# A change to a kernel

A Trainium2 kernel in Tile. Each change is traced through the code before it is run; then its result is given, and at the end why.

## The inputs

From the reference program:

~~~python
D_MODEL = 1024
BATCH = 1
SEQ = 1024
DEPTH = 2
CTX_LEN = 256
GRID_W = 64
ROPE_BASE = 10000.0
NORM_EPS = 1e-6
NEG_INF = -1e30
A_HEADS = 8
A_KV_HEADS = 2
A_HEAD_DIM = 64
A_WIDTH = A_HEADS * A_HEAD_DIM
A_KV_WIDTH = A_KV_HEADS * A_HEAD_DIM
WINDOW = 128
A_BLOCK = 128
B_GROUPS = 8
B_WIDTH = D_MODEL // 2
B_GROUP_DIM = B_WIDTH // B_GROUPS
CHUNK = 128
EVEN_MIX = A_WIDTH + B_WIDTH
EVEN_SPLITS = [A_WIDTH, A_WIDTH + A_KV_WIDTH, A_WIDTH + 2 * A_KV_WIDTH,
               A_WIDTH + 2 * A_KV_WIDTH + B_WIDTH, A_WIDTH + 2 * A_KV_WIDTH + 2 * B_WIDTH]
EVEN_IN = A_WIDTH + 2 * A_KV_WIDTH + 2 * B_WIDTH + EVEN_MIX
C_HEADS = 16
C_NOPE = 64
C_ROPE = 32
C_V = 64
Q_RANK = 256
KV_RANK = 128
C_WIDTH = C_HEADS * C_V
ODD_SPLITS = [Q_RANK, Q_RANK + KV_RANK, Q_RANK + KV_RANK + C_ROPE]
ODD_IN = Q_RANK + KV_RANK + C_ROPE + C_WIDTH
Q_BLOCK = 128
N_EVEN = (DEPTH + 1) // 2
N_ODD = DEPTH // 2
kernel_name = 'hybrid_dit_window_gmlp_mla'
_drawn_inputs = setup_inputs
def setup_inputs(seed: int = 0) -> dict:
    key = jax.random.key(seed)
    ks = jax.random.split(key, 24)
    f32 = jnp.float32
    def nrm(k, shape, s=1.0):
        return jax.random.normal(k, shape, f32) * s
    def w(k, shape, fan_in, g=1.0):
        return nrm(k, shape, g * fan_in ** -0.5)
    def gain(k, shape):
        return 1.0 + nrm(k, shape, 0.05)
    return {
        'x': nrm(ks[0], (BATCH, SEQ, D_MODEL)),
        'c': nrm(ks[1], (BATCH, D_MODEL)),
        'ctx': nrm(ks[2], (BATCH, CTX_LEN, D_MODEL)),
        'c_ctx': nrm(ks[3], (D_MODEL,)),
        'norm_g': gain(ks[4], (DEPTH, D_MODEL)),
        'w_ada': w(ks[5], (DEPTH, D_MODEL, 3 * D_MODEL), D_MODEL, 0.5),
        'b_ada': nrm(ks[6], (DEPTH, 3 * D_MODEL), 0.02),
        'w_in0': w(ks[7], (N_EVEN, D_MODEL, EVEN_IN), D_MODEL),
        'sink0': nrm(ks[8], (N_EVEN, A_HEADS), 0.5),
        'gm_ln_g': gain(ks[9], (N_EVEN, B_WIDTH)),
        'gm_ln_b': nrm(ks[10], (N_EVEN, B_WIDTH), 0.02),
        'gm_ws': w(ks[11], (N_EVEN, B_GROUPS, CHUNK, CHUNK), CHUNK),
        'gm_bs': 1.0 + nrm(ks[12], (N_EVEN, B_GROUPS, CHUNK), 0.02),
        'w_out0': w(ks[13], (N_EVEN, EVEN_MIX, D_MODEL), EVEN_MIX),
        'w_in1': w(ks[14], (N_ODD, D_MODEL, ODD_IN), D_MODEL),
        'q_norm': gain(ks[15], (N_ODD, Q_RANK)),
        'w_qb': w(ks[16], (N_ODD, Q_RANK, C_HEADS * (C_NOPE + C_ROPE)), Q_RANK),
        'kv_norm': gain(ks[17], (N_ODD, KV_RANK)),
        'w_kvb': w(ks[18], (N_ODD, KV_RANK, C_HEADS * (C_NOPE + C_V)), KV_RANK),
        'w_out1': w(ks[19], (N_ODD, C_WIDTH, D_MODEL), C_WIDTH),
        'final_g': gain(ks[20], (D_MODEL,)),
    }
def setup_inputs(seed=0):
    import zlib
    import numpy as np
    out = dict(_drawn_inputs(seed))
    spreads = {}
    factors = {'ctx': 6.076,
     'norm_g': 4.853,
     'b_ada': 4.366,
     'sink0': 8.0,
     'gm_ln_g': 8.0,
     'gm_ln_b': 8.0,
     'gm_bs': 8.0,
     'q_norm': 8.0,
     'w_qb': 3.225,
     'kv_norm': 8.0}
    for name, (base, spread) in spreads.items():
        noise = np.random.default_rng([zlib.crc32(name.encode()), seed]).standard_normal(out[name].shape)
        drawn = base * np.exp(spread * noise) if base else spread * noise
        out[name] = __import__('jax').numpy.asarray(drawn.astype(out[name].dtype))
    for name, factor in factors.items():
        out[name] = (out[name] * factor).astype(out[name].dtype)
    return out
~~~

## The kernel

This version passes the check below. Parts that the changes do not touch are left out, as marked.

~~~python
from contextlib import ExitStack
import concourse.bass as bass
import concourse.tile as tile
from concourse import mybir
from concourse.masks import make_identity
F32 = mybir.dt.float32
F32R = mybir.dt.float32r
BF16 = mybir.dt.bfloat16
AF = mybir.ActivationFunctionType
ALU = mybir.AluOpType
AX = mybir.AxisListType
PSUM = bass.MemoryType.PSUM
DRAM = bass.MemoryType.DRAM
P = 128
D = 1024
KC = D // P
TL = 1024
TC = 256
T = TL + TC
NT = T // P
NTL = TL // P
GROUPS = [(0, 512), (512, 512), (1024, 256)]
EPS = 1e-6
NEG = -1e30
class Kernel:
    def __init__(self, tc, ins, out):
        self.tc = tc
        self.nc = tc.nc
        self.i = ins
        self.out = out
        self.n = 0
    def nm(self, s):
        self.n += 1
        return f"{s}_{self.n}"
    def pool(self, es, name, bufs=1, **kw):
        return es.enter_context(self.tc.tile_pool(name=name, bufs=bufs, **kw))
    def t(self, pool, shape, dt, tag, bufs=None):
        kw = {} if bufs is None else {"bufs": bufs}
        return pool.tile(shape, dt, tag=tag, name=self.nm(tag), **kw)
    def wide(self):
        return self.t(self.ps, [P, 1024], F32, "s", bufs=2)
    def bank(self):
        return self.t(self.ps, [P, 512], F32, "b", bufs=4)
    def hi(self, eng, hi, src):
        nc = self.nc
        if eng == "A":
            nc.scalar.copy(hi, src)
        elif eng == "V":
            nc.vector.tensor_copy(hi, src)
        else:
            nc.gpsimd.tensor_copy(hi, src)
    def lo(self, eng, lo, src, hi):
        e = self.nc.vector if eng == "V" else self.nc.gpsimd
        e.tensor_tensor(lo, src, hi.bitcast(F32), op=ALU.subtract)
    def mm3(self, out, ah, al, bh, bl, start, stop):
        mm = self.nc.tensor.matmul
        mm(out, lhsT=ah, rhs=bh, start=start, stop=False)
        mm(out, lhsT=ah, rhs=bl, start=False, stop=False)
        mm(out, lhsT=al, rhs=bh, start=False, stop=stop)
    def rstd(self, v, n):
        nc = self.nc
        r = self.t(self.small, [P, n], F32, "rs_r", bufs=4)
        w = self.t(self.small, [P, n], F32, "rs_w", bufs=4)
        nc.gpsimd.tensor_tensor(r, v, self.mhalf[:, 0:n], op=ALU.pow)
        nc.vector.tensor_tensor(w, r, r, op=ALU.mult)
        nc.vector.tensor_tensor(w, w, v, op=ALU.mult)
        nc.vector.tensor_scalar(w, w, -0.5, 1.5, op0=ALU.mult, op1=ALU.add)
        nc.vector.tensor_tensor(r, r, w, op=ALU.mult)
        return r
    def rms(self, ss, n, width):
        v = self.t(self.small, [P, n], F32, "rs_v", bufs=4)
        self.nc.vector.tensor_scalar(v, ss, 1.0 / width, EPS, op0=ALU.mult, op1=ALU.add)
        return self.rstd(v, n)
    def raw(self, src, shape):
        r = self.t(self.rawp, [P, D], F32, "raw", bufs=2)
        n = 1
        for s in shape[1:]:
            n *= s
        v = r[:, 0:n]
        if len(shape) == 3:
            v = v.rearrange("p (a b) -> p a b", a=shape[1])
        self.nc.sync.dma_start(v, src)
        return v
    def wblock(self, pool, src, kc=KC, eng=("A", "G")):
        raw = self.raw(src, [P, kc, P])
        step = min(4, kc)
        out = []
        for k in range(0, kc, step):
            h = self.t(pool, [P, step, P], F32R, "w_hi", bufs=3)
            l = self.t(pool, [P, step, P], F32R, "w_lo", bufs=3)
            self.hi(eng[0], h, raw[:, k:k + step])
            self.lo(eng[1], l, raw[:, k:k + step], h)
            out += [(h[:, j], l[:, j]) for j in range(step)]
        return out
    def project(self, w, xh, xl, g0, gn):
        ps = self.bank()[:, 0:gn]
        for _ in self.project_steps(ps, w, xh, xl, g0, gn, len(w)):
            pass
        return ps
    def project_steps(self, ps, w, xh, xl, g0, gn, step):
        for k, (wh, wl) in enumerate(w):
            self.mm3(ps, wh, wl, xh[:, k, g0:g0 + gn], xl[:, k, g0:g0 + gn], k == 0, k == len(w) - 1)
            if k % step == step - 1 and k < len(w) - 1:
                yield
    def silu2(self, out, ps):
        nc = self.nc
        nc.scalar.activation(out, ps, AF.Tanh, scale=0.5)
        nc.vector.scalar_tensor_tensor(out, out, 1.0, ps, op0=ALU.add, op1=ALU.mult)
    def run(self):
        nc = self.nc
        with ExitStack() as es:
            self.cp = cp = self.pool(es, "const")
            self.ps = self.pool(es, "ps", space=PSUM)
            dr = self.pool(es, "dram", space=DRAM)
            self.small = self.pool(es, "small", bufs=2)
            self.rawp = self.pool(es, "raws")
            self.ident = cp.tile([P, P], F32, name="ident")
            make_identity(nc, self.ident)
            self.identb = cp.tile([P, P], BF16, name="identb")
            nc.vector.tensor_copy(self.identb, self.ident)
            self.mhalf = cp.tile([P, 16], F32, name="mhalf")
            nc.vector.memset(self.mhalf, -0.5)
            self.m_prev = cp.tile([P, P], BF16, name="m_prev")
            self.m_next = cp.tile([P, P], BF16, name="m_next")
            for m, s in ((self.m_prev, 1), (self.m_next, -1)):
                nc.gpsimd.memset(m, 0.0)
                nc.gpsimd.affine_select(m, m, pattern=[[s, P]], compare_op=ALU.is_ge, fill=NEG,
                                        base=0, channel_multiplier=-s)
            self.q_d = dr.tile([512, T], F32, name="q_d")
            self.u_d = dr.tile([512, T], F32, name="u_d")
            self.y_d = dr.tile([D, T], F32, name="y_d")
            self.c_d = dr.tile([D, TL], F32, name="c_d")
            self.x1_d = dr.tile([TL, D], F32, name="x1_d")
            self.g1_d = dr.tile([D, TL], F32, name="g1_d")
            self.gate_d = dr.tile([4, 2, 512], F32, name="gate_d")
            self.aT = [cp.tile([P, 2, KC], F32, name=f"aT{l}") for l in range(2)]
            self.sT = [cp.tile([P, 2, KC], F32, name=f"sT{l}") for l in range(2)]
            self.layer0_in()
            self.layer0_out()
            self.layer1_in()
            self.layer1_attention()
            self.layer1_out()
    def ada_setup(self):
        nc, i, cp = self.nc, self.i, self.cp
        cc = cp.tile([P, KC, 2], F32, name="cc")
        nc.sync.dma_start(cc, i["ccT"])
        self.ng = cp.tile([P, 2, KC], F32, name="ng")
        nc.sync.dma_start(self.ng, i["ngT"])
        self.bt = self.wap.tile([P, 3, 512], F32, name="bt", bufs=1)
        nc.sync.dma_start(self.bt, i["bada"])
        self.cs = cp.tile([P, KC, 32], F32, name="cs")
        nc.vector.memset(self.cs, 0.0)
        th = cp.tile([P, KC, 2], F32, name="cth")
        nc.scalar.activation(th, cc, AF.Tanh, scale=0.5)
        nc.vector.tensor_scalar(th, th, 0.5, 0.5, op0=ALU.mult, op1=ALU.add)
        nc.vector.tensor_tensor(self.cs[:, :, 0:2], th, cc, op=ALU.mult)
    def ada_load(self, bank, k):
        nc, i = self.nc, self.i
        wa = self.t(self.wap, [P, 2048], F32, "wa")
        rows = slice(k * P, (k + 1) * P)
        if bank < 2:
            nc.sync.dma_start(wa, i["w_ada"][bank, rows, 0:2048])
        else:
            nc.sync.dma_start(wa.rearrange("p (l c) -> p l c", l=2),
                              i["w_ada"][:, rows, 2048:3072].rearrange("l p c -> p l c"))
        return wa
    def ada_mm(self, k, wa, ps):
        for g in range(4):
            self.nc.tensor.matmul(ps[32 * g:32 * g + 32, 0:512], lhsT=self.cs[:, k, :],
                                  rhs=wa[:, g * 512:(g + 1) * 512], start=k == 0, stop=k == KC - 1)
    def ada_end(self, bank, ps):
        nc = self.nc
        at = self.t(self.wap, [P, 512], F32, "at", bufs=1)
        nc.vector.tensor_tensor(at, ps[:, 0:512], self.bt[:, bank], op=ALU.add)
        if bank == 2:
            for g in range(4):
                nc.sync.dma_start(self.gate_d[g], at[32 * g:32 * g + 2, :])
            return
        tp = self.bank()
        for j in range(4):
            nc.tensor.transpose(tp[:, j * P:(j + 1) * P], at[:, j * P:(j + 1) * P], self.ident)
        ad = self.t(self.wap, [P, 4, 4, 2], F32, "ad", bufs=1)
        nc.vector.tensor_copy(ad, tp.rearrange("p (j g q) -> p j g q", j=4, g=4)[:, :, :, 0:2])
        for r in range(2):
            v = lambda a: a.rearrange("p (g j) -> p g j", g=2)
            w = lambda s: ad[:, :, s:s + 2, r].rearrange("p j g -> p g j")
            nc.vector.scalar_tensor_tensor(v(self.aT[bank][:, r]), w(2), 1.0, v(self.ng[:, bank]),
                                           op0=ALU.add, op1=ALU.mult)
            nc.vector.tensor_copy(v(self.sT[bank][:, r]), w(0))
    def gate_tile(self, pool, layer, r):
        g = self.t(pool, [P, 2, 512], F32, "gate_bc", bufs=1)
        for h in range(2):
            self.nc.sync.dma_start(g[:, h], self.gate_d[2 * layer + h, r].partition_broadcast(P))
        return g
    def layer0_in(self):
        nc, i = self.nc, self.i
        es_h = ExitStack()
        hp = self.pool(es_h, "hT0")
        hh = hp.tile([P, KC, T], F32R, name="h0h")
        hl = hp.tile([P, KC, T], F32R, name="h0l")
        wp = self.pool(es_h, "w0")
        es_a = ExitStack()
        self.wap = self.pool(es_a, "wa", bufs=3)
        self.es_at = ExitStack()
        kp = self.pool(self.es_at, "kv0", side="right")
        self.vt = kp.tile([P, NT, P], F32, name="vt")
        self.kk = [[kp.tile([P, T], F32R, name=f"k{a}{b}") for a in "hl"] for b in range(2)]
        es_p = ExitStack()
        xp = self.pool(es_p, "xp", bufs=4, side="right")
        self.ada_setup()
        def load(g0, gn):
            xs = []
            for j in range(gn // P):
                x = self.t(xp, [P, D], F32, "x", bufs=6)
                nc.sync.dma_start(x, i["xs"][g0 + j * P:g0 + (j + 1) * P, :])
                xs.append(x)
            return xs
        def norm(xs):
            n = len(xs)
            ss = self.t(self.small, [P, 4], F32, "ss")
            for j, x in enumerate(xs):
                junk = self.t(xp, [P, D], BF16, "junk", bufs=1)
                nc.scalar.activation(junk, x, AF.Square, accum_out=ss[:, j:j + 1])
            r = self.rms(ss[:, 0:n], n, D)
            for j in range(n):
                nc.vector.tensor_scalar_mul(xs[j], xs[j], r[:, j:j + 1])
        def flip(xs, c, tp):
            for j, x in enumerate(xs):
                nc.tensor.transpose(tp[:, j * P:(j + 1) * P], x[:, c * P:(c + 1) * P], self.ident)
            return tp
        def modulate(g0, gn, c, tp):
            rr = 0 if g0 < TL else 1
            hf = self.t(xp, [P, 512], F32, "hf", bufs=3)
            nc.scalar.activation(hf[:, :gn], tp[:, :gn], AF.Identity,
                                 bias=self.sT[0][:, rr, c:c + 1], scale=self.aT[0][:, rr, c:c + 1])
            self.hi("V", hh[:, c, g0:g0 + gn], hf[:, :gn])
            self.lo("V" if c % 2 else "G", hl[:, c, g0:g0 + gn], hf[:, :gn], hh[:, c, g0:g0 + gn])
        xs0 = load(*GROUPS[0])
        aps = self.bank()
        was = [self.ada_load(0, k) for k in range(3)]
        norm(xs0)
        tps = {}
        for c in range(4):
            if c % 2 == 0:
                wd = self.wide()
            tps[c] = flip(xs0, c, wd[:, (c % 2) * 512:(c % 2 + 1) * 512])
        for c in range(4, 6):
            tps[c] = flip(xs0, c, self.bank())
        w = None
        for k in range(KC):
            self.ada_mm(k, was[k], aps)
            if k + 3 < KC:
                was.append(self.ada_load(0, k + 3))
            if k == 1:
                w = self.wblock(wp, i["w0"][8], eng=("A", "G"))
        xs1 = load(*GROUPS[1])
        self.ada_end(0, aps)
        for c in range(6):
            modulate(*GROUPS[0], c, tps[c])
        for c in range(6, KC):
            modulate(*GROUPS[0], c, flip(xs0, c, self.bank()))
        norm(xs1)
        for c in range(KC):
            modulate(*GROUPS[1], c, flip(xs1, c, self.bank()))
        xs2 = load(*GROUPS[2])
        norm(xs2)
        for c in range(KC):
            modulate(*GROUPS[2], c, flip(xs2, c, self.bank()))
        es_p.close()
        es_r = ExitStack()
        rp = self.pool(es_r, "rp", bufs=2, side="right")
        ca = rp.tile([P, TL], F32, name="ca", bufs=1)
        sa = rp.tile([P, TL], F32, name="sa", bufs=1)
        nc.sync.dma_start(ca, i["ca"])
        nc.sync.dma_start(sa, i["sa"])
        swap = [(k + 16) % 32 for k in range(32)]
        ada = [(b, k) for b in (1, 2) for k in range(KC)]
        aps = None
        for j in range(5):
            if j:
                w = self.wblock(wp, i["w0"][8 + j], eng=("A", "G"))
            dst = self.t(rp, [P, T], F32, "qk")
            for g0, gn in GROUPS:
                ps = self.project(w, hh, hl, g0, gn)
                d = dst[:, g0:g0 + gn]
                nc.scalar.copy(d, ps)
                if g0 < TL:
                    sh = self.t(rp, [P, 512], F32, "sh")
                    nc.vector.stream_shuffle(sh, d, swap)
                    nc.gpsimd.tensor_tensor(d, d, ca[:, g0:g0 + gn], op=ALU.mult)
                    nc.vector.tensor_tensor(sh, sh, sa[:, g0:g0 + gn], op=ALU.mult)
                    nc.vector.tensor_tensor(d, d, sh, op=ALU.add)
            if j == 0:
                for b in range(2):
                    r, o = slice(64 * b, 64 * b + 64), slice(64 - 64 * b, 128 - 64 * b)
                    kh, kl = self.kk[b]
                    self.hi("A", kh[r], dst[r])
                    self.lo("V", kl[r], dst[r], kh[r])
                    nc.vector.tensor_copy(kh[o], kh[r].bitcast(F32))
                    nc.vector.tensor_copy(kl[o], kl[r].bitcast(F32))
            else:
                nc.sync.dma_start(self.q_d[(j - 1) * P:j * P, :], dst)
            for _ in range(4 if j == 4 else 3):
                if not ada:
                    break
                b, k = ada.pop(0)
                if k == 0:
                    aps = self.bank()
                self.ada_mm(k, self.ada_load(b, k), aps)
                if k == KC - 1:
                    self.ada_end(b, aps)
        es_r.close()
        es_a.close()
        es_b = ExitStack()
        bp = self.pool(es_b, "bp", side="right")
        sg = bp.tile([P, 4, T], F32, name="sg")
        es_m = ExitStack()
        mp = self.pool(es_m, "mp", bufs=2, side="right")
        vwh = mp.tile([P, KC, 640], F32R, name="vwh", bufs=1)
        vwl = mp.tile([P, KC, 640], F32R, name="vwl", bufs=1)
        wsT = mp.tile([P, 8, P], F32, name="wsT", bufs=1)
        lng = mp.tile([P, 512], F32, name="lng", bufs=1)
        lnb = mp.tile([P, 512], F32, name="lnb", bufs=1)
        bsb = mp.tile([P, 4, P], F32, name="bsb", bufs=1)
        for k in range(KC):
            raw = self.raw(i["wv"][k], [P, 640])
            self.hi("A", vwh[:, k], raw)
            self.lo("V" if k % 2 else "G", vwl[:, k], raw, vwh[:, k])
        nc.sync.dma_start(wsT, i["wsT"])
        nc.sync.dma_start(lng, i["ln_g"].partition_broadcast(P))
        nc.sync.dma_start(lnb, i["ln_b"].partition_broadcast(P))
        for hf in range(2):
            nc.sync.dma_start(bsb[64 * hf:64 * hf + 64], i["bs"][hf].partition_broadcast(64))
        for j in range(4):
            w = self.wblock(wp, i["w0"][j])
            for g0, gn in GROUPS:
                ps = self.project(w, hh, hl, g0, gn)
                nc.scalar.activation(sg[:, j, g0:g0 + gn], ps, AF.Gelu)
        def spatial(t, z):
            tp = self.bank()
            for g in range(8):
                o = tp[64 * (g % 2):64 * (g % 2) + 64, (g // 2) * P:(g // 2 + 1) * P]
                nc.tensor.matmul(o, lhsT=z[:, g * 64:(g + 1) * 64], rhs=wsT[:, g], start=True, stop=True)
            sb = self.t(mp, [P, 4, P], F32, "sb", bufs=1)
            nc.vector.tensor_tensor(sb, tp.rearrange("p (a b) -> p a b", a=4), bsb, op=ALU.add)
            u = sg[:, :, t * P:(t + 1) * P]
            nc.vector.tensor_tensor(u, u, sb, op=ALU.mult)
            nc.sync.dma_start(self.u_d[:, t * P:(t + 1) * P].rearrange("(a p) c -> p a c", p=P), u)
        prev = None
        for t in range(NT):
            ps = self.wide()
            for hf in range(2):
                for k in range(KC):
                    self.mm3(ps[:, hf * 512:hf * 512 + 320], hh[:, k, t * P:(t + 1) * P],
                             hl[:, k, t * P:(t + 1) * P], vwh[:, k, hf * 320:(hf + 1) * 320],
                             vwl[:, k, hf * 320:(hf + 1) * 320], k == 0, k == KC - 1)
            nc.vector.tensor_copy(self.vt[:, t], ps[:, 0:P])
            z = self.t(mp, [P, 512], F32, "z")
            nc.scalar.activation(z[:, 0:192], ps[:, P:320], AF.Gelu)
            nc.scalar.activation(z[:, 192:512], ps[:, 512:832], AF.Gelu)
# ... lines 361 to 366 left out
            r = self.rstd(v, 1)
            nc.vector.tensor_scalar(z, z, mv[:, 0:1], r[:, 0:1], op0=ALU.subtract, op1=ALU.mult)
            nc.gpsimd.tensor_tensor(z, z, lng, op=ALU.mult)
            nc.gpsimd.tensor_tensor(z, z, lnb, op=ALU.add)
            if prev:
                spatial(*prev)
            prev = (t, z)
        spatial(*prev)
        es_m.close()
        es_b.close()
        yp = self.pool(self.es_at, "ya", bufs=2, side="right")
        ap = self.pool(self.es_at, "attA", bufs=4, side="right")
        es_g = ExitStack()
        gp = self.pool(es_g, "gp", bufs=2, side="right")
        self.ya = {}
        def gate(j, kind):
            if kind == "a":
                w = self.wblock(wp, i["w0"][13 + j])
                self.ya[j] = self.t(yp, [P, T], F32, "ya")
            else:
                w = self.wblock(wp, i["w0"][4 + j])
                ub = self.t(gp, [P, T], F32, "ub", bufs=1)
                nc.sync.dma_start(ub, self.u_d[j * P:(j + 1) * P, :])
            for g0, gn in GROUPS:
                ps = self.bank()[:, 0:gn]
                yield from self.project_steps(ps, w, hh, hl, g0, gn, 3)
                if kind == "a":
                    self.silu2(self.ya[j][:, g0:g0 + gn], ps)
                else:
                    gg = self.t(gp, [P, 512], F32, "gg")
                    self.silu2(gg[:, :gn], ps)
                    nc.vector.scalar_tensor_tensor(gg[:, :gn], gg[:, :gn], 0.5, ub[:, g0:g0 + gn],
                                                   op0=ALU.mult, op1=ALU.mult)
                    nc.sync.dma_start(self.y_d[512 + j * P:512 + (j + 1) * P, g0:g0 + gn], gg[:, :gn])
                yield
        for _ in gate(0, "a"):
# ... lines 403 to 405 left out
        closed = False
        for n, _ in enumerate(self.attention0(ap)):
            if not closed:
                if next(dense, "end") == "end":
                    closed = True
                    es_g.close()
                    es_h.close()
                    self.load_wo()
        assert closed
    def load_wo(self):
        self.es_wo = ExitStack()
        wop = self.pool(self.es_wo, "wo")
        self.woh = wop.tile([P, KC, D], F32R, name="woh")
        self.wol = wop.tile([P, KC, D], F32R, name="wol")
        for k in range(KC):
            raw = self.raw(self.i["w_out0"][k * P:(k + 1) * P, :], [P, D])
            self.hi("A", self.woh[:, k], raw)
            self.lo("G", self.wol[:, k], raw, self.woh[:, k])
    def attention0(self, ap):
        nc, i = self.nc, self.i
        scale = 64 ** -0.5
        nsink = ap.tile([P, 8], F32, name="nsink", bufs=1)
        nc.sync.dma_start(nsink, i["sink"].partition_broadcast(P))
        sink = ap.tile([P, 8], F32, name="sink", bufs=1)
        nc.vector.tensor_copy(sink, nsink)
        nc.vector.tensor_scalar_mul(nsink, nsink, -1.0)
        def queries(hp):
            qf = self.t(ap, [P, T], F32, "qf", bufs=1)
            nc.sync.dma_start(qf, self.q_d[hp * P:(hp + 1) * P, :])
            out = []
            for e in range(2):
                r, o = slice(64 * e, 64 * e + 64), slice(64 - 64 * e, 128 - 64 * e)
                qs = self.t(ap, [P, T], F32R, "qs", bufs=3)
                self.hi("A", qs[r], qf[r])
                self.lo("V", qs[o], qf[r], qs[r])
                out.append(qs)
            return out
        def front(h, qt, qs, kk):
            kh, kl = kk
            s = self.wide()
# ... lines 446 to 475 left out
        def back(p, tiles):
            n = len(tiles)
            pt = self.t(ap, [P, 5, P], F32, "pt")
            for a in range(0, n, 4):
                m = min(4, n - a)
                tp = self.bank()
                for j in range(m):
                    nc.tensor.transpose(tp[:, j * P:(j + 1) * P], p[:, (a + j) * P:(a + j + 1) * P], self.ident)
                e = nc.scalar.copy if a == 0 else nc.vector.tensor_copy
                e(pt[:, a:a + m], tp[:, 0:m * P].rearrange("p (a b) -> p a b", a=m))
            return pt
        def av(hp, qt, pts, tiles, acc):
            o = (qt % 2) * P
            for j, kt in enumerate(tiles):
                for e in range(2):
                    nc.tensor.matmul(acc[64 * e:64 * e + 64, o:o + P],
                                     lhsT=self.vt[:, kt, (hp // 2) * 64:(hp // 2) * 64 + 64],
                                     rhs=pts[e][:, j], start=j == 0, stop=j == len(tiles) - 1)
            if qt % 2:
                cols = slice((qt - 1) * P, (qt + 1) * P)
                y = self.ya[hp][:, cols]
                nc.vector.scalar_tensor_tensor(y, acc[:, 0:2 * P], 0.5, y, op0=ALU.mult, op1=ALU.mult)
                nc.sync.dma_start(self.y_d[hp * P:(hp + 1) * P, cols], y)
        pend, pts, accs = [], {}, {}
        def finish(u):
            hp, qt, e, p, tiles = u
            pts[e] = back(p, tiles)
            if e == 1:
                if qt % 2 == 0:
                    accs[0] = self.bank()
                av(hp, qt, pts, tiles, accs[0])
# ... lines 507 to 520 left out
    def layer0_out(self):
# ... lines 522 to 569 left out
        for t in range(NT):
            cur = (t, *front(t))
            if t == 0:
# ... lines 573 to 575 left out
                self.h1h = hp.tile([P, KC, T], F32R, name="h1h")
                self.h1l = hp.tile([P, KC, T], F32R, name="h1l")
# ... lines 578 to 583 left out
    def layer1_in(self):
# ... lines 585 to 587 left out
        self.qnh = lp.tile([P, 2, TL], F32R, name="qnh")
        self.qnl = lp.tile([P, 2, TL], F32R, name="qnl")
        self.kvh = lp.tile([P, T], F32R, name="kvh")
        self.kvl = lp.tile([P, T], F32R, name="kvl")
        self.pk = lp.tile([P, T], F32, name="pk")
        self.cc = lp.tile([P, TL], F32, name="cct")
        self.scn = lp.tile([P, TL], F32, name="sct")
        qn = lp.tile([P, 2], F32, name="qn")
        kn = lp.tile([P, 1], F32, name="kn")
        gp = self.pool(self.es_h1, "g1", bufs=2, side="right")
        def gates(js):
            for j in js:
                w = self.wblock(gp, i["w1g"][j])
                for g0, gn in GROUPS[:2]:
                    ps = self.project(w, self.h1h, self.h1l, g0, gn)
                    gg = self.t(gp, [P, 512], F32, "gg")
                    self.silu2(gg, ps)
                    nc.sync.dma_start(self.g1_d[j * P:(j + 1) * P, g0:g0 + gn], gg)
# ... lines 606 to 608 left out
        wh = ip.tile([P, KC, 416], F32R, name="w1h", bufs=1)
        wl = ip.tile([P, KC, 416], F32R, name="w1l", bufs=1)
# ... lines 611 to 618 left out
        swap = [k ^ 8 for k in range(32)]
# ... lines 620 to 648 left out
        for g0, gn in GROUPS:
# ... lines 650 to 686 left out
    def open_attention1(self):
        nc = self.nc
        self.es_c1 = ExitStack()
        k1 = self.pool(self.es_c1, "c1keep")
        self.kring = [[(k1.tile([P, T], F32R, name=f"kh0{e}"), k1.tile([P, T], F32R, name=f"kl0{e}"))
                       for e in range(2)]]
        self.vpool = [k1]
        self.es_c1t = ExitStack()
        self.c1 = self.pool(self.es_c1t, "c1temp", bufs=2)
        self.qpool = [self.c1]
        self.kpe(0)
    def kpe(self, par):
        for kh, kl in self.kring[par]:
            self.hi("A", kh[64:96], self.pk[64:96])
            self.lo("V", kl[64:96], self.pk[64:96], kh[64:96])
    def prep_first(self):
        self.v4, self.pe, self.wq, self.pq = {}, {}, {}, {}
        for p in (self.prep_v(0), self.prep_pair(0), self.prep_pe(0)):
            for _ in p:
                pass
        self.prep_q(0, 0)
    QG = 256
# ... lines 709 to 711 left out
        raw = self.raw(i["wkv_v"][:, cols], [P, 256])
# ... lines 713 to 733 left out
        swap = [k ^ 8 for k in range(32)]
        for g0, gn in GROUPS[:2]:
# ... lines 736 to 754 left out
        for g0, gn in GROUPS:
# ... lines 756 to 766 left out
        tp = self.bank()
# ... lines 768 to 783 left out
    def layer1_attention(self):
        nc, i = self.nc, self.i
        scale = 96 ** -0.5
        QG = self.QG
        self.es_c2 = ExitStack()
        self.k2 = k2 = self.pool(self.es_c2, "c2keep", side="right")
        self.kring.append([(k2.tile([P, T], F32R, name=f"kh1{e}"), k2.tile([P, T], F32R, name=f"kl1{e}"))
# ... lines 791 to 795 left out
        self.kpe(1)
        def qk(q, k, j, out, g0, gn):
            (qh, ql), (kh, kl) = q, k
            c = slice(j * P, (j + 1) * P)
            self.mm3(out, qh[0:96, c], ql[0:96, c], kh[0:96, g0:g0 + gn], kl[0:96, g0:g0 + gn], True, True)
        def softmax(s, s1):
            st = self.t(c2, [P, 8], F32, "stC", bufs=6)
            p = self.t(c2, [P, T], F32, "p", bufs=4)
            nc.vector.reduce_max(st[:, 0:1], s, axis=AX.X)
            nc.vector.reduce_max(st[:, 1:2], s1, axis=AX.X)
            nc.vector.tensor_scalar(st[:, 2:3], st[:, 0:1], st[:, 1:2], -scale, op0=ALU.max, op1=ALU.mult)
            nc.scalar.activation(p[:, 0:TL], s, AF.Exp, bias=st[:, 2:3], scale=scale, accum_out=st[:, 3:4])
            nc.scalar.activation(p[:, TL:T], s1, AF.Exp, bias=st[:, 2:3], scale=scale, accum_out=st[:, 4:5])
            nc.vector.tensor_tensor(st[:, 5:6], st[:, 3:4], st[:, 4:5], op=ALU.add)
            nc.vector.reciprocal(st[:, 6:7], st[:, 5:6])
            nc.vector.tensor_scalar_mul(p, p, st[:, 6:7])
            return p
        def flip(p, pt, j, a, eng):
            m = min(4, NT - a)
            tp = self.bank()
            for b in range(m):
                nc.tensor.transpose(tp[:, b * P:(b + 1) * P], p[:, (a + b) * P:(a + b + 1) * P], self.ident)
            eng(pt[:, a:a + m, j * P:(j + 1) * P], tp[:, 0:m * P].rearrange("p (a b) -> p a b", a=m))
# ... lines 819 to 833 left out
        LAG = 3
        ps, pts = {}, {}
# ... lines 836 to 849 left out
        for n in range(len(units) + LAG):
            b = back(n - LAG) if n >= LAG else iter(())
            if n < len(units):
                hp, qg, e, j = units[n]
                q, k = self.pq[(hp, qg)][e], self.kring[hp % 2][e]
                s = self.wide()
                qk(q, k, j, s[:, 0:512], 0, 512)
                next(b, None)
                qk(q, k, j, s[:, 512:1024], 512, 512)
                next(b, None)
                s1 = self.bank()
                qk(q, k, j, s1[:, 0:256], 1024, 256)
                ps[n] = softmax(s, s1[:, 0:256])
            for _ in b:
                pass
            if n < len(units):
# ... lines 866 to 870 left out
                if u == 0 and hp < 7:
                    v = self.prep_v(hp // 2 + 1) if hp % 2 else iter(())
                    kk, pe = self.prep_pair(hp + 1), self.prep_pe(hp // 2 + 1) if hp % 2 else iter(())
                if hp < 7:
                    next({0: v, 2: v, 3: v, 4: v, 6: v, 7: v, 5: kk, 8: kk, 10: kk, 11: kk, 9: pe, 12: pe, 13: pe}.get(u, iter(())), None)
            if n == len(units) - 12:
                self.load_wo1(0, 3)
        es.close()
        self.es_c1t.close()
        self.load_wo1(3, 8)
    def load_wo1(self, k0, k1):
# ... lines 882 to 884 left out
        for k in range(k0, k1):
            if k in (0, 1):
                h, l = ring[k]
            elif k in (3, 4):
                h, l = ring[k - 1]
            else:
                pool, tag, bufs = (self.vpool[0], "v4", 1) if k == 2 else (self.k2, "pt", 3)
                w = self.t(pool, [P, 2, D], F32R, tag, bufs=bufs)
                h, l = w[:, 0], w[:, 1]
            h, l = h[:, 0:D], l[:, 0:D]
            raw = self.raw(self.i["w_out1"][k * P:(k + 1) * P, :], [P, D])
            self.hi("A", h, raw)
            self.lo("G" if k < 3 else "V", l, raw, h)
            self.wo1.append((h, l))
    def layer1_out(self):
        nc, i = self.nc, self.i
        es = ExitStack()
        op = self.pool(es, "out1", bufs=2)
        gate = self.gate_tile(op, 1, 0)
        fg = op.tile([P, D], F32, name="fg", bufs=1)
        nc.sync.dma_start(fg, i["final_g"].partition_broadcast(P))
        for t in range(NTL):
# ... lines 907 to 909 left out
            yl = self.t(op, [P, KC, P], F32R, "yl")
            self.hi("A", yh, yf)
            self.lo("V", yl, yf, yh)
            x = self.t(op, [P, D], F32, "x", bufs=2)
            nc.sync.dma_start(x, self.x1_d[t * P:(t + 1) * P, :])
            ps = self.wide()
            ss = self.t(self.small, [P, 2], F32, "ss1")
            for h in range(2):
                cols = slice(h * 512, (h + 1) * 512)
                for k, (wh, wl) in enumerate(self.wo1):
                    self.mm3(ps[:, cols], yh[:, k], yl[:, k], wh[:, cols], wl[:, cols], k == 0, k == KC - 1)
                nc.vector.tensor_tensor(ps[:, cols], ps[:, cols], gate[:, h], op=ALU.mult)
                nc.vector.tensor_tensor(x[:, cols], x[:, cols], ps[:, cols], op=ALU.add)
                nc.scalar.activation(ps[:, cols], x[:, cols], AF.Square, accum_out=ss[:, h:h + 1])
            nc.vector.tensor_tensor(ss[:, 0:1], ss[:, 0:1], ss[:, 1:2], op=ALU.add)
            r = self.rms(ss[:, 0:1], 1, D)
            o = self.t(op, [P, D], F32, "o", bufs=2)
            nc.vector.scalar_tensor_tensor(o, x, r[:, 0:1], fg, op0=ALU.mult, op1=ALU.mult)
            nc.sync.dma_start(self.out[t * P:(t + 1) * P, :], o)
        es.close()
        self.es_c2.close()
        self.es_c1.close()
        self.es_l1.close()
def _layout(inputs):
    import numpy as np
    g = {k: np.asarray(v) for k, v in inputs.items()}
    a = {}
    a["xs"] = np.concatenate([g["x"][0], g["ctx"][0]], axis=0)
    col = lambda v: v.reshape(KC, P).T
    a["ccT"] = np.stack([col(g["c"][0]), col(g["c_ctx"])], axis=-1)
    a["ngT"] = np.stack([col(g["norm_g"][0]), col(g["norm_g"][1])], axis=1)
    bada = np.zeros((P, 3, 512), np.float32)
    b = g["b_ada"].reshape(2, 6, 512)
    banks = [[b[0, j] for j in range(4)], [b[1, j] for j in range(4)], [b[0, 4], b[0, 5], b[1, 4], b[1, 5]]]
    for n, rows in enumerate(banks):
        for j, row in enumerate(rows):
            bada[32 * j:32 * j + 2, n] = row
    a["bada"] = bada
    a["w_ada"] = g["w_ada"]
    w = g["w_in0"][0]
    starts = ([768 + 128 * j for j in range(4)] + [1792 + 512 + 128 * j for j in range(4)] + [512]
              + [128 * j for j in range(4)] + [1792 + 128 * j for j in range(4)])
    blk = lambda m, s, kc: m[:, s:s + P].reshape(kc, P, P).transpose(1, 0, 2)
    a["w0"] = np.stack([blk(w, s, KC) for s in starts])
    a["wv"] = np.concatenate([w[:, 640:768], w[:, 1280:1792]], axis=1).reshape(KC, P, 640)
    a["wsT"] = g["gm_ws"][0].transpose(2, 0, 1)
    a["ln_g"] = g["gm_ln_g"][0]
# ... lines 957 to 961 left out
    a["w1a"] = w[:, 0:416]
    a["w1g"] = np.stack([blk(w, 416 + 128 * j, KC) for j in range(8)])
    a["qnT"] = g["q_norm"][0].reshape(2, P).T
    a["kvnT"] = g["kv_norm"][0].reshape(1, P).T
    w = g["w_qb"][0].reshape(256, 16, 96)
    wn = w[:, :, 0:64].reshape(256, 1024)
    wp = w[:, :, 64:96].reshape(256, 512)
    a["wq_n"] = np.stack([blk(wn, 128 * j, 2) for j in range(8)])
    a["wq_p"] = np.stack([blk(wp, 128 * j, 2) for j in range(4)])
    w = g["w_kvb"][0].reshape(128, 16, 128)
    a["wkv_k"] = w[:, :, 0:64].reshape(128, 1024)
    a["wkv_v"] = w[:, :, 64:128].reshape(128, 1024)
    a["w_out1"] = g["w_out1"][0]
    a["final_g"] = g["final_g"]
    tok = np.arange(TL)
    pos = np.stack([tok // 64, tok % 64]).astype(np.float32)
    for names, hd in ((("ca", "sa"), 64), (("cc", "sc"), 32)):
        half = hd // 4
        dim = np.arange(P) % hd
        inv = (10000.0 ** (-np.arange(half, dtype=np.float32) / np.float32(half))).astype(np.float32)
        ang = pos[dim // (2 * half)] * inv[dim % half][:, None]
        sign = np.where(dim % (2 * half) < half, -1.0, 1.0).astype(np.float32)[:, None]
        a[names[0]] = np.cos(ang).astype(np.float32)
        a[names[1]] = (np.sin(ang) * sign).astype(np.float32)
    return {k: np.ascontiguousarray(v, dtype=np.float32) for k, v in a.items()}
def kernel(**inputs):
    import numpy as np
    import concourse.bacc as bacc
    from concourse.bass_utils import run_bass_kernel_spmd
    nc = bacc.Bacc("TRN2", target_bir_lowering=False, num_devices=1)
    arrays, ins = {}, {}
    for name, a in _layout(inputs).items():
        arrays[f"in_{name}_dram"] = a
        ins[name] = nc.dram_tensor(f"in_{name}_dram", a.shape, mybir.dt.from_np(a.dtype), kind="ExternalInput").ap()
    out = nc.dram_tensor("out_0_dram", (TL, D), F32, kind="ExternalOutput").ap()
    with tile.TileContext(nc) as tc:
        Kernel(tc, ins, out).run()
    r = run_bass_kernel_spmd(nc, [arrays], core_ids=[0])
    return r.results[0]["out_0_dram"].reshape(1, TL, D)
~~~

## The check

Each version is built for the chip and then run in the instruction-level simulator with its race detector on. The run must end, and the outputs must be finite and agree with the reference within bounds. A version can fail by a data race, a semaphore race, a deadlock, NaN or inf, wrong values, a read of memory that it has not written, or a refusal by the build. The simulator fills memory that was never written with NaN and refuses most reads of bytes that still belong to an earlier tile. Tile gives a tile its slot at its first write; tiles of one tag take their slots in the order in which the code first writes them, while other ready work may be reordered; a deadlock over slots is found when the kernel is built. The race detector takes semaphore waits and drains, with what follows from them, as order. Queue order serves between TensorE's matmuls and transposes, except in the row-tile case below; on another engine it does not order a compute instruction's write after an earlier compute instruction's read, whatever the distance. It also counts as data races, when nothing orders them, two engines on one PSUM bank and 32-partition quadrant, reads included; two matmuls from different row tiles of one tiling mode into one bank and quadrant; and two Pool instructions in which different Q7 cores both read or both write the same 16 partitions, the cores being counted from each operand's start partition. A wait on an engine's compute instruction covers its earlier compute instructions. Most reads of SBUF or PSUM bytes last written under another tensor's name are refused, padding included.

## Change 1, to the kernel above

~~~diff
--- before.py
+++ after.py
@@ -86,8 +86,8 @@
         step = min(4, kc)
         out = []
         for k in range(0, kc, step):
-            h = self.t(pool, [P, step, P], F32R, "w_hi", bufs=3)
-            l = self.t(pool, [P, step, P], F32R, "w_lo", bufs=3)
+            h = self.t(pool, [P, step, P], F32R, "w_hi", bufs=4)
+            l = self.t(pool, [P, step, P], F32R, "w_lo", bufs=4)
             self.hi(eng[0], h, raw[:, k:k + step])
             self.lo(eng[1], l, raw[:, k:k + step], h)
             out += [(h[:, j], l[:, j]) for j in range(step)]
@@ -147,7 +147,9 @@
         self.ng = cp.tile([P, 2, KC], F32, name="ng")
         nc.sync.dma_start(self.ng, i["ngT"])
         self.bt = self.wap.tile([P, 3, 512], F32, name="bt", bufs=1)
-        nc.sync.dma_start(self.bt, i["bada"])
+        nc.gpsimd.memset(self.bt, 0.0)
+        for g in range(4):
+            nc.sync.dma_start(self.bt[32 * g:32 * g + 2], i["bada"][g])
         self.cs = cp.tile([P, KC, 32], F32, name="cs")
         nc.vector.memset(self.cs, 0.0)
         th = cp.tile([P, KC, 2], F32, name="cth")
@@ -156,18 +158,18 @@
         nc.vector.tensor_tensor(self.cs[:, :, 0:2], th, cc, op=ALU.mult)
     def ada_load(self, bank, k):
         nc, i = self.nc, self.i
-        wa = self.t(self.wap, [P, 2048], F32, "wa")
-        rows = slice(k * P, (k + 1) * P)
-        if bank < 2:
-            nc.sync.dma_start(wa, i["w_ada"][bank, rows, 0:2048])
-        else:
-            nc.sync.dma_start(wa.rearrange("p (l c) -> p l c", l=2),
-                              i["w_ada"][:, rows, 2048:3072].rearrange("l p c -> p l c"))
-        return wa
-    def ada_mm(self, k, wa, ps):
+        was = []
+        for h in range(2):
+            wa = self.t(self.wap, [P, D], F32, "wa")
+            layer, c0 = (bank, h * D) if bank < 2 else (h, 2 * D)
+            nc.sync.dma_start(wa, i["w_ada"][layer, k * P:(k + 1) * P, c0:c0 + D])
+            was.append(wa)
+        return was
+    def ada_mm(self, k, was, ps):
         for g in range(4):
             self.nc.tensor.matmul(ps[32 * g:32 * g + 32, 0:512], lhsT=self.cs[:, k, :],
-                                  rhs=wa[:, g * 512:(g + 1) * 512], start=k == 0, stop=k == KC - 1)
+                                  rhs=was[g // 2][:, (g % 2) * 512:(g % 2 + 1) * 512],
+                                  start=k == 0, stop=k == KC - 1)
     def ada_end(self, bank, ps):
         nc = self.nc
         at = self.t(self.wap, [P, 512], F32, "at", bufs=1)
@@ -200,7 +202,7 @@
         hl = hp.tile([P, KC, T], F32R, name="h0l")
         wp = self.pool(es_h, "w0")
         es_a = ExitStack()
-        self.wap = self.pool(es_a, "wa", bufs=3)
+        self.wap = self.pool(es_a, "wa", bufs=5)
         self.es_at = ExitStack()
         kp = self.pool(self.es_at, "kv0", side="right")
         self.vt = kp.tile([P, NT, P], F32, name="vt")
@@ -211,7 +213,7 @@
         def load(g0, gn):
             xs = []
             for j in range(gn // P):
-                x = self.t(xp, [P, D], F32, "x", bufs=6)
+                x = self.t(xp, [P, D], F32, "x", bufs=5)
                 nc.sync.dma_start(x, i["xs"][g0 + j * P:g0 + (j + 1) * P, :])
                 xs.append(x)
             return xs
@@ -230,86 +232,87 @@
             return tp
         def modulate(g0, gn, c, tp):
             rr = 0 if g0 < TL else 1
-            hf = self.t(xp, [P, 512], F32, "hf", bufs=3)
+            hf = self.t(xp, [P, 512], F32, "hf", bufs=2)
             nc.scalar.activation(hf[:, :gn], tp[:, :gn], AF.Identity,
                                  bias=self.sT[0][:, rr, c:c + 1], scale=self.aT[0][:, rr, c:c + 1])
             self.hi("V", hh[:, c, g0:g0 + gn], hf[:, :gn])
             self.lo("V" if c % 2 else "G", hl[:, c, g0:g0 + gn], hf[:, :gn], hh[:, c, g0:g0 + gn])
-        xs0 = load(*GROUPS[0])
+        es_r = ExitStack()
+        xs = [load(*GROUPS[0])]
         aps = self.bank()
         was = [self.ada_load(0, k) for k in range(3)]
-        norm(xs0)
+        norm(xs[0])
         tps = {}
         for c in range(4):
             if c % 2 == 0:
                 wd = self.wide()
-            tps[c] = flip(xs0, c, wd[:, (c % 2) * 512:(c % 2 + 1) * 512])
+            tps[c] = flip(xs[0], c, wd[:, (c % 2) * 512:(c % 2 + 1) * 512])
         for c in range(4, 6):
-            tps[c] = flip(xs0, c, self.bank())
-        w = None
+            tps[c] = flip(xs[0], c, self.bank())
         for k in range(KC):
             self.ada_mm(k, was[k], aps)
             if k + 3 < KC:
                 was.append(self.ada_load(0, k + 3))
-            if k == 1:
-                w = self.wblock(wp, i["w0"][8], eng=("A", "G"))
-        xs1 = load(*GROUPS[1])
+        ws = [self.wblock(wp, i["w0"][8 + j], eng=("A", "G")) for j in range(2)]
         self.ada_end(0, aps)
-        for c in range(6):
-            modulate(*GROUPS[0], c, tps[c])
-        for c in range(6, KC):
-            modulate(*GROUPS[0], c, flip(xs0, c, self.bank()))
-        norm(xs1)
         for c in range(KC):
-            modulate(*GROUPS[1], c, flip(xs1, c, self.bank()))
-        xs2 = load(*GROUPS[2])
-        norm(xs2)
-        for c in range(KC):
-            modulate(*GROUPS[2], c, flip(xs2, c, self.bank()))
-        es_p.close()
-        es_r = ExitStack()
+            modulate(*GROUPS[0], c, tps[c] if c < 6 else flip(xs[0], c, self.bank()))
+        xs.append(load(*GROUPS[1]))
         rp = self.pool(es_r, "rp", bufs=2, side="right")
         ca = rp.tile([P, TL], F32, name="ca", bufs=1)
         sa = rp.tile([P, TL], F32, name="sa", bufs=1)
         nc.sync.dma_start(ca, i["ca"])
         nc.sync.dma_start(sa, i["sa"])
+        xs.append(load(*GROUPS[2]))
         swap = [(k + 16) % 32 for k in range(32)]
+        def qk(w, dst, g0, gn):
+            ps = self.project(w, hh, hl, g0, gn)
+            d = dst[:, g0:g0 + gn]
+            nc.scalar.copy(d, ps)
+            if g0 < TL:
+                sh = self.t(rp, [P, 512], F32, "sh", bufs=1)
+                nc.vector.stream_shuffle(sh, d, swap)
+                nc.gpsimd.tensor_tensor(d, d, ca[:, g0:g0 + gn], op=ALU.mult)
+                nc.vector.tensor_tensor(sh, sh, sa[:, g0:g0 + gn], op=ALU.mult)
+                nc.vector.tensor_tensor(d, d, sh, op=ALU.add)
         ada = [(b, k) for b in (1, 2) for k in range(KC)]
-        aps = None
-        for j in range(5):
-            if j:
-                w = self.wblock(wp, i["w0"][8 + j], eng=("A", "G"))
-            dst = self.t(rp, [P, T], F32, "qk")
-            for g0, gn in GROUPS:
-                ps = self.project(w, hh, hl, g0, gn)
-                d = dst[:, g0:g0 + gn]
-                nc.scalar.copy(d, ps)
-                if g0 < TL:
-                    sh = self.t(rp, [P, 512], F32, "sh")
-                    nc.vector.stream_shuffle(sh, d, swap)
-                    nc.gpsimd.tensor_tensor(d, d, ca[:, g0:g0 + gn], op=ALU.mult)
-                    nc.vector.tensor_tensor(sh, sh, sa[:, g0:g0 + gn], op=ALU.mult)
-                    nc.vector.tensor_tensor(d, d, sh, op=ALU.add)
-            if j == 0:
-                for b in range(2):
-                    r, o = slice(64 * b, 64 * b + 64), slice(64 - 64 * b, 128 - 64 * b)
-                    kh, kl = self.kk[b]
-                    self.hi("A", kh[r], dst[r])
-                    self.lo("V", kl[r], dst[r], kh[r])
-                    nc.vector.tensor_copy(kh[o], kh[r].bitcast(F32))
-                    nc.vector.tensor_copy(kl[o], kl[r].bitcast(F32))
-            else:
-                nc.sync.dma_start(self.q_d[(j - 1) * P:j * P, :], dst)
-            for _ in range(4 if j == 4 else 3):
+        def ada_step(n):
+            for _ in range(n):
                 if not ada:
-                    break
+                    return
                 b, k = ada.pop(0)
                 if k == 0:
-                    aps = self.bank()
-                self.ada_mm(k, self.ada_load(b, k), aps)
+                    self.ada_ps = self.bank()
+                self.ada_mm(k, self.ada_load(b, k), self.ada_ps)
                 if k == KC - 1:
-                    self.ada_end(b, aps)
+                    self.ada_end(b, self.ada_ps)
+        dst = [self.t(rp, [P, T], F32, "qk") for j in range(2)]
+        for n, (g0, gn) in enumerate(GROUPS):
+            for j in range(2):
+                qk(ws[j], dst[j], g0, gn)
+            if n < 2:
+                norm(xs[n + 1])
+                for c in range(KC):
+                    modulate(*GROUPS[n + 1], c, flip(xs[n + 1], c, self.bank()))
+            else:
+                ada_step(2)
+        for b in range(2):
+            r, o = slice(64 * b, 64 * b + 64), slice(64 - 64 * b, 128 - 64 * b)
+            kh, kl = self.kk[b]
+            self.hi("A", kh[r], dst[0][r])
+            self.lo("V", kl[r], dst[0][r], kh[r])
+            nc.vector.tensor_copy(kh[o], kh[r].bitcast(F32))
+            nc.vector.tensor_copy(kl[o], kl[r].bitcast(F32))
+        nc.sync.dma_start(self.q_d[0:P, :], dst[1])
+        for j in range(1, 4):
+            w = self.wblock(wp, i["w0"][9 + j], eng=("A", "G"))
+            d = self.t(rp, [P, T], F32, "qk")
+            for g0, gn in GROUPS:
+                qk(w, d, g0, gn)
+                ada_step(2 if g0 < TL else 1)
+            nc.sync.dma_start(self.q_d[j * P:(j + 1) * P, :], d)
         es_r.close()
+        es_p.close()
         es_a.close()
         es_b = ExitStack()
         bp = self.pool(es_b, "bp", side="right")
@@ -322,10 +325,6 @@
         lng = mp.tile([P, 512], F32, name="lng", bufs=1)
         lnb = mp.tile([P, 512], F32, name="lnb", bufs=1)
         bsb = mp.tile([P, 4, P], F32, name="bsb", bufs=1)
-        for k in range(KC):
-            raw = self.raw(i["wv"][k], [P, 640])
-            self.hi("A", vwh[:, k], raw)
-            self.lo("V" if k % 2 else "G", vwl[:, k], raw, vwh[:, k])
         nc.sync.dma_start(wsT, i["wsT"])
         nc.sync.dma_start(lng, i["ln_g"].partition_broadcast(P))
         nc.sync.dma_start(lnb, i["ln_b"].partition_broadcast(P))
@@ -336,15 +335,19 @@
             for g0, gn in GROUPS:
                 ps = self.project(w, hh, hl, g0, gn)
                 nc.scalar.activation(sg[:, j, g0:g0 + gn], ps, AF.Gelu)
+            for k in range(2 * j, 2 * j + 2):
+                raw = self.raw(i["wv"][k], [P, 640])
+                self.hi("A", vwh[:, k], raw)
+                self.lo("V", vwl[:, k], raw, vwh[:, k])
         def spatial(t, z):
             tp = self.bank()
             for g in range(8):
                 o = tp[64 * (g % 2):64 * (g % 2) + 64, (g // 2) * P:(g // 2 + 1) * P]
                 nc.tensor.matmul(o, lhsT=z[:, g * 64:(g + 1) * 64], rhs=wsT[:, g], start=True, stop=True)
-            sb = self.t(mp, [P, 4, P], F32, "sb", bufs=1)
-            nc.vector.tensor_tensor(sb, tp.rearrange("p (a b) -> p a b", a=4), bsb, op=ALU.add)
+            tv = tp.rearrange("p (a b) -> p a b", a=4)
+            nc.vector.tensor_tensor(tv, tv, bsb, op=ALU.add)
             u = sg[:, :, t * P:(t + 1) * P]
-            nc.vector.tensor_tensor(u, u, sb, op=ALU.mult)
+            nc.vector.tensor_tensor(u, u, tv, op=ALU.mult)
             nc.sync.dma_start(self.u_d[:, t * P:(t + 1) * P].rearrange("(a p) c -> p a c", p=P), u)
         prev = None
         for t in range(NT):
@@ -938,13 +941,9 @@
     col = lambda v: v.reshape(KC, P).T
     a["ccT"] = np.stack([col(g["c"][0]), col(g["c_ctx"])], axis=-1)
     a["ngT"] = np.stack([col(g["norm_g"][0]), col(g["norm_g"][1])], axis=1)
-    bada = np.zeros((P, 3, 512), np.float32)
     b = g["b_ada"].reshape(2, 6, 512)
     banks = [[b[0, j] for j in range(4)], [b[1, j] for j in range(4)], [b[0, 4], b[0, 5], b[1, 4], b[1, 5]]]
-    for n, rows in enumerate(banks):
-        for j, row in enumerate(rows):
-            bada[32 * j:32 * j + 2, n] = row
-    a["bada"] = bada
+    a["bada"] = np.stack([np.stack([np.stack([rows[j] for rows in banks])] * 2) for j in range(4)])
     a["w_ada"] = g["w_ada"]
     w = g["w_in0"][0]
     starts = ([768 + 128 * j for j in range(4)] + [1792 + 512 + 128 * j for j in range(4)] + [512]
@@ -994,7 +993,7 @@
         arrays[f"in_{name}_dram"] = a
         ins[name] = nc.dram_tensor(f"in_{name}_dram", a.shape, mybir.dt.from_np(a.dtype), kind="ExternalInput").ap()
     out = nc.dram_tensor("out_0_dram", (TL, D), F32, kind="ExternalOutput").ap()
-    with tile.TileContext(nc) as tc:
+    with tile.TileContext(nc, schedule_with_timeline_sim=True) as tc:
         Kernel(tc, ins, out).run()
     r = run_bass_kernel_spmd(nc, [arrays], core_ids=[0])
     return r.results[0]["out_0_dram"].reshape(1, TL, D)
~~~

### Trace

1. The hunks, in the diff's order.
   - `wblock`: tags `w_hi`, `w_lo` go from 3 to 4 slots, in every pool that calls it.
   - `ada_setup`: `bt` is zeroed by Pool, then four DMAs fill two partitions each.
   - `ada_load`/`ada_mm`: one [P,2048] tile becomes two [P,1024] tiles of tag `wa`.
   - `wap` goes from 3 to 5 bufs, `x` from 6 to 5, `hf` from 3 to 2.
   - Main part of `layer0_in`: `rp` opens while `xp` is open, K and the first Q block are interleaved with normalisation, `ada_step` spreads the later ada work, `sh` has one slot.
   - The `wv` load moves into the gelu loop, with `lo` on "V".
   - `spatial`: `sb` goes; the sum is written in place in PSUM.
   - `_layout`: `bada` changes shape. `TileContext` gets `schedule_with_timeline_sim=True`.

2. `bada`. The inner stack over `banks` gives [3,512], doubled to [2,3,512], and over j it is [4,2,3,512]. `i["bada"][g]` is [2,3,512] and `self.bt[32 * g:32 * g + 2]` is [2,3,512]. Row 32g+r, bank n holds `banks[n][g]`, as the old loop placed it. `ada_end` reads all 128 partitions of `bt`; are the other 120 written? `nc.gpsimd.memset(self.bt, 0.0)` writes them under the same tile, and the DMAs are ordered behind it by the tracked write-after-write dependency. F32 memset to SBUF is legal on Pool.

3. Ada indices. Bank 0: h=0 loads columns 0:1024, h=1 loads 1024:2048; g=3 reads `was[1][:, 512:1024]`, columns 1536:2048, equal to the old `wa[:, 1536:2048]`. Bank 2: `layer, c0 = (h, 2048)`, so g=0,1 take layer 0 and g=2,3 layer 1, as the old "l p c" layout did. The four matmuls still write four different column tiles with K=128, so there is one row tile, and each quadrant has its own start at k=0.

4. `wa` slots. Three loads before any matmul make six tiles, and there are five slots. Does tile 5 wait for something that waits for it? Tile 5 needs tile 0 released, which needs `ada_mm(0)` with tiles 0 and 1, `cs` and the bank `aps`. Those come from earlier DMAs and ScalarE/VectorE work. Then load 3 writes tiles 6 and 7: tile 6 needs tile 1 (`ada_mm(0)`), tile 7 needs tile 2 (`ada_mm(1)`), which reads tiles 2 and 3 only. Last trip: load 7 writes tiles 14 and 15, needing tiles 9 and 10, read by `ada_mm(4)` and `ada_mm(5)`. Each waits on a strictly earlier step, so no cycle.

5. `x` slots, five of them. Tiles 0-3 are xs[0], 4-7 xs[1], 8-9 xs[2]. Tile 4 takes the fifth slot; 5, 6, 7 and 8 take those of 0-3 after all eight flips of group 0. Tile 9 waits for a slot of xs[1], whose flips come later in the code, in trip n=0. Does any of that need a DMA behind tile 9? Trip n=0 uses `ws` (raws loaded earlier), `hh`, `ca`, `sa` (issued before xs[2]), then `norm(xs[1])` and flips. None needs a later transfer. The version before the change already wrote `xs1` tiles ahead of the flips c=6,7 that freed their slots. No cycle.

6. PSUM banks, tag "b" with four. First writes run c4, c5, aps, the `tp` of `ada_end(0)`; c6 then takes c4's after its `modulate`, or another released one. In the `GROUPS` loop no ada bank is held. Afterwards `self.ada_ps` holds one and three rotate; `ada_end` takes one more. Tag "s" with two wides fills the other four banks, 8 in all.

7. Ada count: 16 entries. `ada_step(2)` at n=2 gives 2, then 2+2+1 per j: 7, 12, and in j=3 14, 16, then the return on an empty list. `ada_end(2)` therefore runs before `es_a.close()`. `self.ada_ps` is set at k=0 of each bank.

8. Read before write in the reorder. `qk(ws[j], dst[j], g0, gn)` reads `hh`, `hl` columns of group n. Group 0 is modulated before the loop; groups 1 and 2 in trips 0 and 1. `ws` holds four `w_hi` and four `w_lo` tiles, exactly the four slots; the next `wblock` waits for the group-2 projections. `dst` takes both `qk` slots; `d` of j=1 waits for the `kk` copies, j=2 for the DMA from `dst[1]`. Blocks: `w0[9]` goes to q_d[0:128], `w0[9+j]` to q_d[128j:], equal to the old mapping. The kk copies read `dst[0]`, written in all three groups.

9. Pool stack. On the right: kv0, xp, rp; closed rp, then xp. On the left `wa` is last and closes next. The nesting holds.

10. Space at the new peak, in bytes per partition. Const 2816 (printed tiles), raws 8192, `hh`+`hl` 81920, `w0` 2·4·2048 = 16384, `wa` 5·4096+6144+2048+128 = 28800, kv0 5120+20480 = 25600, xp 5·4096+2048+2·2048 = 26624, rp 4096+4096+10240+2048 = 20480. The sum is 210816, plus `small`. The Trainium skill puts usable SBUF at about 208 KiB, leaving about 2,000 for `small`. Its printed tags are `rs_r`, `rs_w`, `rs_v` at four slots and `ss`, `ss1` at two: 16 tiles of at most 32 bytes, 512. A few unseen tags of similar size would still fit. It is tight, and some hidden tiles are out of view.

11. Space in the `mp` stage: 2816+8192+81920+16384+25600, plus `sg` 20480, plus mp 40960+4096+4096+2048+4096 = 55296. The sum is 210688 plus `small`, within the same limit thanks to the removed `sb`. Other `wblock` callers grow by 2 to 4 KiB; their totals are left out, so no sum can be formed.

12. `spatial`. `nc.vector.tensor_tensor(tv, tv, bsb, op=ALU.add)` has one PSUM input, one SBUF input and an F32 PSUM output. The Trainium skill says two PSUM inputs would read the second as zeros; here and in `nc.vector.tensor_tensor(u, u, tv, op=ALU.mult)` there is only one. Are all bytes of `tp` written? Eight matmuls cover two 64-partition halves by four 128-column blocks, all of [128,512]. A later start in the same quadrant clears bits, not data, and nothing accumulates. The VectorE write-then-read is on one tile and gets a tracked semaphore, and the transfer to `u_d` follows the write of `u`.

13. The `wv` move. k runs 2j, 2j+1 for j=0..3, all eight; `vwh`, `vwl` are first read in the t loop afterwards. `raw` has two slots and each is released by `hi` and `lo`. The subtraction on VectorE is the one that odd k already used.

14. Pool cores. The new Pool work starts at partition 0, as do the neighbouring subtractions, `ca` multiplications and memsets; the removed Pool `lo` calls leave no wait that others used.

15. `schedule_with_timeline_sim=True` changes the scheduling order only, as far as its name shows; the Trainium skill does not say. Dependencies and slot order from steps 4 to 8 hold for any order that Tile may choose.

16. Weighing. No printed line gives a race, a wrong index or an unwritten read. The riskiest new access is the DMA into x tile 9, closed by `norm(xs[n + 1])` and the flips needing nothing after it. The residual doubt is space: about 1.5 KiB spare after printed `small` tags, and unseen totals in layer 1. The forecast is a pass, with a build refusal for space as the likeliest failure.

Verdict before the run: it passes the check (chance of passing: 77 in 100).

### Result

The version passed the check.

## Why change 1 passed

A near version deadlocked:

~~~text
DeadlockException: Deadlock detected!
Tile x_33_254 (needed by I-255, InstDMACopy from kernel.py::215) is waiting for a slot of tag 'x' of pool 'xp' (bufs=6); all of that tag's slots are held by x_1_133, x_2_135, x_31_250, x_32_252, x_3_137, x_4_139.
If the tiles on a line above must be live at the same time, raise bufs= for their tag or give some of them another tag.
  line 997, in kernel: with tile.TileContext(nc, linearize=True) as tc:
~~~

From that version to this one (the hunks that bear on the fault; 8 others are left out):

~~~diff
--- before.py
+++ after.py
@@ -212,5 +214,5 @@
             xs = []
             for j in range(gn // P):
-                x = self.t(xp, [P, D], F32, "x", bufs=6)
+                x = self.t(xp, [P, D], F32, "x", bufs=5)
                 nc.sync.dma_start(x, i["xs"][g0 + j * P:g0 + (j + 1) * P, :])
                 xs.append(x)
@@ -231,42 +233,30 @@
         def modulate(g0, gn, c, tp):
             rr = 0 if g0 < TL else 1
-            hf = self.t(xp, [P, 512], F32, "hf", bufs=3)
+            hf = self.t(xp, [P, 512], F32, "hf", bufs=2)
             nc.scalar.activation(hf[:, :gn], tp[:, :gn], AF.Identity,
                                  bias=self.sT[0][:, rr, c:c + 1], scale=self.aT[0][:, rr, c:c + 1])
             self.hi("V", hh[:, c, g0:g0 + gn], hf[:, :gn])
             self.lo("V" if c % 2 else "G", hl[:, c, g0:g0 + gn], hf[:, :gn], hh[:, c, g0:g0 + gn])
-        xs0 = load(*GROUPS[0])
+        es_r = ExitStack()
+        xs = [load(*GROUPS[0])]
         aps = self.bank()
         was = [self.ada_load(0, k) for k in range(3)]
-        norm(xs0)
+        norm(xs[0])
         tps = {}
         for c in range(4):
             if c % 2 == 0:
                 wd = self.wide()
-            tps[c] = flip(xs0, c, wd[:, (c % 2) * 512:(c % 2 + 1) * 512])
+            tps[c] = flip(xs[0], c, wd[:, (c % 2) * 512:(c % 2 + 1) * 512])
         for c in range(4, 6):
-            tps[c] = flip(xs0, c, self.bank())
-        w = None
+            tps[c] = flip(xs[0], c, self.bank())
         for k in range(KC):
             self.ada_mm(k, was[k], aps)
             if k + 3 < KC:
                 was.append(self.ada_load(0, k + 3))
-            if k == 1:
-                w = self.wblock(wp, i["w0"][8], eng=("A", "G"))
-        xs1 = load(*GROUPS[1])
+        ws = [self.wblock(wp, i["w0"][8 + j], eng=("A", "G")) for j in range(2)]
         self.ada_end(0, aps)
-        for c in range(6):
-            modulate(*GROUPS[0], c, tps[c])
-        for c in range(6, KC):
-            modulate(*GROUPS[0], c, flip(xs0, c, self.bank()))
-        norm(xs1)
         for c in range(KC):
-            modulate(*GROUPS[1], c, flip(xs1, c, self.bank()))
-        xs2 = load(*GROUPS[2])
-        norm(xs2)
-        for c in range(KC):
-            modulate(*GROUPS[2], c, flip(xs2, c, self.bank()))
-        es_p.close()
-        es_r = ExitStack()
+            modulate(*GROUPS[0], c, tps[c] if c < 6 else flip(xs[0], c, self.bank()))
+        xs.append(load(*GROUPS[1]))
         rp = self.pool(es_r, "rp", bufs=2, side="right")
         ca = rp.tile([P, TL], F32, name="ca", bufs=1)
@@ -274,41 +264,54 @@
         nc.sync.dma_start(ca, i["ca"])
         nc.sync.dma_start(sa, i["sa"])
+        xs.append(load(*GROUPS[2]))
         swap = [(k + 16) % 32 for k in range(32)]
+        def qk(w, dst, g0, gn):
+            ps = self.project(w, hh, hl, g0, gn)
+            d = dst[:, g0:g0 + gn]
+            nc.scalar.copy(d, ps)
+            if g0 < TL:
+                sh = self.t(rp, [P, 512], F32, "sh", bufs=1)
+                nc.vector.stream_shuffle(sh, d, swap)
+                nc.gpsimd.tensor_tensor(d, d, ca[:, g0:g0 + gn], op=ALU.mult)
+                nc.vector.tensor_tensor(sh, sh, sa[:, g0:g0 + gn], op=ALU.mult)
+                nc.vector.tensor_tensor(d, d, sh, op=ALU.add)
         ada = [(b, k) for b in (1, 2) for k in range(KC)]
-        aps = None
-        for j in range(5):
-            if j:
-                w = self.wblock(wp, i["w0"][8 + j], eng=("A", "G"))
-            dst = self.t(rp, [P, T], F32, "qk")
-            for g0, gn in GROUPS:
-                ps = self.project(w, hh, hl, g0, gn)
-                d = dst[:, g0:g0 + gn]
-                nc.scalar.copy(d, ps)
-                if g0 < TL:
-                    sh = self.t(rp, [P, 512], F32, "sh")
-                    nc.vector.stream_shuffle(sh, d, swap)
-                    nc.gpsimd.tensor_tensor(d, d, ca[:, g0:g0 + gn], op=ALU.mult)
-                    nc.vector.tensor_tensor(sh, sh, sa[:, g0:g0 + gn], op=ALU.mult)
-                    nc.vector.tensor_tensor(d, d, sh, op=ALU.add)
-            if j == 0:
-                for b in range(2):
-                    r, o = slice(64 * b, 64 * b + 64), slice(64 - 64 * b, 128 - 64 * b)
-                    kh, kl = self.kk[b]
-                    self.hi("A", kh[r], dst[r])
-                    self.lo("V", kl[r], dst[r], kh[r])
-                    nc.vector.tensor_copy(kh[o], kh[r].bitcast(F32))
-                    nc.vector.tensor_copy(kl[o], kl[r].bitcast(F32))
-            else:
-                nc.sync.dma_start(self.q_d[(j - 1) * P:j * P, :], dst)
-            for _ in range(4 if j == 4 else 3):
+        def ada_step(n):
+            for _ in range(n):
                 if not ada:
-                    break
+                    return
                 b, k = ada.pop(0)
                 if k == 0:
-                    aps = self.bank()
-                self.ada_mm(k, self.ada_load(b, k), aps)
+                    self.ada_ps = self.bank()
+                self.ada_mm(k, self.ada_load(b, k), self.ada_ps)
                 if k == KC - 1:
-                    self.ada_end(b, aps)
+                    self.ada_end(b, self.ada_ps)
+        dst = [self.t(rp, [P, T], F32, "qk") for j in range(2)]
+        for n, (g0, gn) in enumerate(GROUPS):
+            for j in range(2):
+                qk(ws[j], dst[j], g0, gn)
+            if n < 2:
+                norm(xs[n + 1])
+                for c in range(KC):
+                    modulate(*GROUPS[n + 1], c, flip(xs[n + 1], c, self.bank()))
+            else:
+                ada_step(2)
+        for b in range(2):
+            r, o = slice(64 * b, 64 * b + 64), slice(64 - 64 * b, 128 - 64 * b)
+            kh, kl = self.kk[b]
+            self.hi("A", kh[r], dst[0][r])
+            self.lo("V", kl[r], dst[0][r], kh[r])
+            nc.vector.tensor_copy(kh[o], kh[r].bitcast(F32))
+            nc.vector.tensor_copy(kl[o], kl[r].bitcast(F32))
+        nc.sync.dma_start(self.q_d[0:P, :], dst[1])
+        for j in range(1, 4):
+            w = self.wblock(wp, i["w0"][9 + j], eng=("A", "G"))
+            d = self.t(rp, [P, T], F32, "qk")
+            for g0, gn in GROUPS:
+                qk(w, d, g0, gn)
+                ada_step(2 if g0 < TL else 1)
+            nc.sync.dma_start(self.q_d[j * P:(j + 1) * P, :], d)
         es_r.close()
+        es_p.close()
         es_a.close()
         es_b = ExitStack()
@@ -995,5 +994,5 @@
         ins[name] = nc.dram_tensor(f"in_{name}_dram", a.shape, mybir.dt.from_np(a.dtype), kind="ExternalInput").ap()
     out = nc.dram_tensor("out_0_dram", (TL, D), F32, kind="ExternalOutput").ap()
-    with tile.TileContext(nc, linearize=True) as tc:
+    with tile.TileContext(nc, schedule_with_timeline_sim=True) as tc:
         Kernel(tc, ins, out).run()
     r = run_bass_kernel_spmd(nc, [arrays], core_ids=[0])
~~~

The easiest break is tag `x`: ten tiles for few slots, with loads written ahead of the transposes that free earlier tiles. The near version loads `xs1` while all four `xs0` tiles are still needed by the `flip(xs0, c, self.bank())` calls for c=6,7. Four plus two fills `bufs=6`. The message names that state: x_33_254, the third `xs1` tile, waits while x_1 to x_4, x_31 and x_32 hold the slots.

`linearize=True`, which from its name and this failure likely keeps code order, leaves the freeing flips behind the waiting DMA. The kernel before the change has the same lines and passes under plain `tile.TileContext(nc)`, where other ready work may run first.

Here `xs.append(load(*GROUPS[1]))` follows all eight group-0 flips. Yet `xs.append(load(*GROUPS[2]))` still runs ahead: with five slots its second tile needs one of `xs[1]`, flipped only in trip n=0. No dependency of that trip leads back to that DMA, so a reordering scheduler can finish it, and the `TileContext` line without `linearize=True` permits this. With `linearize=True`, this version would likely stop earlier, at `wa`: six tiles are loaded into five slots before any `ada_mm` (not run).

On a chip. No chip run of this version is shown, and a pass in the simulator leaves that open.

The trace in hindsight. The forecast was right. Step 5 decided it: it counted the `x` slots and asked whether trip n=0 needs anything behind tile 9.

Step 4's "Each waits on a strictly earlier step" is false in code order: `wa` tile 5 waits for `ada_mm(0)`, tile 7 for `ada_mm(1)` and tile 15 for `ada_mm(5)`, all written after those loads. Step 6's "In the `GROUPS` loop no ada bank is held" is false: trip n=2 runs `ada_step(2)`, which takes `self.ada_ps`. Step 15's "hold for any order" covers the orders that Tile may choose here, not strict code order, which would block at those loads.

The pass settles the space doubts of steps 10 and 11, including the layer-1 totals, which rested on left-out lines, and the scheduler flag.

To carry over. When a change moves loads or alters `bufs` or the `TileContext` mode, count each tag's live tiles in code order. Where a load precedes the reads that free its slot, check that reordering is allowed and that those reads need nothing behind that load.
